# A change to a kernel

A Trainium2 kernel in raw Bass. Each change is traced through the code before it is run; then its result is given, and at the end why.

## The inputs

From the reference program:

~~~python
D_MODEL = 1024
BATCH = 1
SEQ = 512
DEPTH = 2
DEC_BATCH = 8
DEC_SEQ = 4
PAST_LEN = 512
PAGE_SIZE = 128
N_MIXERS = 2
N_ATTN_LAYERS = (DEPTH + 1) // 2
N_REC_LAYERS = DEPTH // 2
N_HEADS = 16
HEAD_DIM = D_MODEL // N_HEADS
KV_GROUPS = 2
HEADS_PER_GROUP = N_HEADS // KV_GROUPS
CMP_BLOCK = 32
CMP_STRIDE = 16
CMP_HIDDEN = 256
SEL_BLOCK = 64
SEL_TOPK = 16
WINDOW = 512
Q_BLOCK = 64
NSA_Q_COLS = N_HEADS * HEAD_DIM
NSA_KV_COLS = 6 * KV_GROUPS * HEAD_DIM
NSA_IN_COLS = NSA_Q_COLS + NSA_KV_COLS + 3 * N_HEADS
ATTN_SCALE = HEAD_DIM ** -0.5
FORCE_SCORE = 1e6
NEG_INF = -1e30
D_RNN = D_MODEL
RG_BLOCKS = 4
RG_BLOCK_DIM = D_RNN // RG_BLOCKS
RG_CONV = 4
RG_C = 8.0
D_FF = 3 * D_MODEL
FFN_CONV = 3
D_PLE = 256
ALPHA = (2 * DEPTH) ** 0.25
BETA = (8 * DEPTH) ** -0.25
LN_EPS = 1e-5
kernel_name = 'nsa_rglru_convffn_hybrid_step'
~~~

The reference program's inputs, by name, type and shape:

~~~text
x_prompt: float32 [1, 512, 1024]
x_sample: float32 [8, 4, 1024]
cache_nsa_kv: float32 [1, 40, 128, 4, 2, 64]
cache_nsa_win: float32 [1, 8, 512, 2, 2, 64]
state_rglru_h: float32 [1, 8, 1024]
state_rglru_conv: float32 [1, 8, 3, 1024]
state_ffn_conv: float32 [2, 8, 2, 6144]
page_table: int32 [8, 4]
p_prompt: float32 [2, 1, 512, 256]
p_sample: float32 [2, 8, 4, 256]
nsa_w_in: float32 [1, 1024, 1840]
nsa_w_out: float32 [1, 1024, 1024]
nsa_cmp_pe: float32 [1, 2, 32, 64]
nsa_cmp_w1: float32 [1, 2, 32, 64, 256]
nsa_cmp_b1: float32 [1, 2, 256]
nsa_cmp_w2: float32 [1, 2, 256, 64]
rg_w_in: float32 [1, 1024, 2048]
rg_conv_w: float32 [1, 4, 1024]
rg_conv_b: float32 [1, 1024]
rg_gate_a_w: float32 [1, 4, 256, 256]
rg_gate_a_b: float32 [1, 1024]
rg_gate_x_w: float32 [1, 4, 256, 256]
rg_gate_x_b: float32 [1, 1024]
rg_lambda: float32 [1, 1024]
rg_w_out: float32 [1, 1024, 1024]
ffn_w_up: float32 [2, 1024, 6144]
ffn_conv_w: float32 [2, 3, 6144]
ffn_conv_b: float32 [2, 6144]
ffn_w_down: float32 [2, 3072, 1024]
ln_mix_g: float32 [2, 1024]
ln_mix_b: float32 [2, 1024]
ln_ffn_g: float32 [2, 1024]
ln_ffn_b: float32 [2, 1024]
ple_w_proj: float32 [2, 256, 1024]
ple_w_gate: float32 [2, 1024, 1024]
~~~

## The kernel

This version passes the check below. Parts that the changes do not touch are left out, as marked.

~~~python
from contextlib import ExitStack
import numpy as np
import concourse.bass as bass
from concourse import mybir
F32 = mybir.dt.float32
F32R = mybir.dt.float32r
BF16 = mybir.dt.bfloat16
I32 = mybir.dt.int32
ALU = mybir.AluOpType
ACT = mybir.ActivationFunctionType
AX_X = mybir.AxisListType.X
P = 128
# ... lines 13 to 16 left out
HALF = 272
# ... lines 18 to 83 left out
def build(nc, a, outs):
    ctx = ExitStack()
    with ctx:
# ... lines 87 to 91 left out
        RING_AT = nc.sbuf_base
        RAW_AT = RING_AT - 4 * RAWS * CH
        HI, LO = sb("HI", SLOTS * CH, F32R), sb("LO", SLOTS * CH, F32R)
        XH, XL = sb("XH", OPW, F32R), sb("XL", OPW, F32R)
        GH, GL = sb("GH", OPW, F32R), sb("GL", OPW, F32R)
        X_AT = nc.sbuf_base
        GL_AT = X_AT - 4 * OPW
        GH_AT = GL_AT - 4 * OPW
        X = sb("X", KT * TOK)
        PAR = sb("PAR", NPAR)
        IDENT, ONES = sb("IDENT", P), sb("ONES", P)
        DIAG, DMASK = sb("DIAG", P, F32R), sb("DMASK", P, F32R)
        CMASK = sb("CMASK", 4 * 32)
        SMASK = sb("SMASK", 8)
        SMALL = sb("SMALL", 512)
        CWS = sb("CWS", 16)
        PAGE = sb("PAGE", NB * PAGES, I32, parts=1)
        NA = (nc.sbuf_bytes_remaining if not callable(nc.sbuf_bytes_remaining) else nc.sbuf_bytes_remaining()) // 4 - 8
        ARENA_AT = nc.sbuf_base
        ARENA = sb("ARENA", NA)
        def over(name, base, col, cols):
            return nc.alloc_sbuf_tensor_at(name, [P, cols], F32R, offset=base + 4 * col)[:, :]
        PS = ctx.enter_context(nc.psum_tensor("PS", [P, 8, 512], F32))
        def carve(at, sizes):
            views = []
            for n in sizes:
                views.append(ARENA[:, at:at + n])
                at += n
            assert at <= NA, (at, NA)
            return views, at
        sizes = [8192, 1024, 192, 256, 256, 192, 16, 128, 2048, 1024, 1024, 1024]
        (CACHE, VM, KS, QS, KC, GT, GS, _, KT4, KR, XPR, VH_), at = carve(0, sizes)
        (W2, AT, HS, HPR, GTC), _ = carve(at, [256, 578, 1024, 128, TOK])
        at_kcz, at_kt4 = sum(sizes[:7]), sum(sizes[:8])
# ... lines 126 to 132 stand in the diff
        QF = X[:, 0:NJ * SEQ].rearrange("p (j t) -> p j t", j=NJ)
        QS2 = [t[:, 0:NJ * SEQ].rearrange("p (j t) -> p j t", j=NJ) for t in (GH, GL)]
        PCH = [GH[:, 4096:4608], over("PCH1", ARENA_AT, at + 2048, 512)]
        PCL = [[GL[:, 4096:4352], GL[:, 4352:4608]], [over("PCL1", X_AT, 4096, 256), XH[:, 4352:4608]]]
        def shares(name, base, col, kts):
            return over(name, base, col, 2 * kts * 512).rearrange("p (r k q) -> p r k q", r=2, k=kts)
        PTSH = [shares("PTSH0", RING_AT, 4096, 2), shares("PTSH1", RING_AT, 0, 4)]
        PTSL = [shares("PTSL0", RING_AT, 6144, 2), shares("PTSL1", X_AT, 0, 4)]
        CACHE1 = [nc.alloc_sbuf_tensor_at(name, [P, 4096], F32, offset=base)[:, :]
                  for name, base in (("SEL1", GH_AT), ("WIN1", GL_AT))]
        KEPT = [[CACHE[:, 0:4096], CACHE[:, 4096:8192]], CACHE1]
        def kept(hb, r):
            return KEPT[hb][r].rearrange("p (b n c) -> p b n c", b=4, n=PAGES)
        PT2 = [t.rearrange("p (r k) -> p r k", r=2) for t in (XPR, KR)]
        OS2 = [VH_[:, 0:P], VH_[:, P:2 * P]]
        OTMP = VH_[:, 512:704]
        PTM2 = [KT4[:, 1024 + 384 * e:1408 + 384 * e].rearrange("p (r q) -> p r q", r=3) for e in range(2)]
        PMS2 = [KT4[:, 512 * e:512 * e + 512] for e in range(2)]
        (PP, SQ, RS, LT, PRAW), at_ln = carve(0, [KT * TOK, 2 * TOK, TOK, 2 * TOK, 2 * TOK])
        (EXT, CV, G1, PR, ST, CS), _ = carve(at_ln, [4 * U, 4 * U, U, TOK, 48 * 16, 48 * 18])
        (MP, XS2, DELTA), _ = carve(16160, [TOK, TOK, TOK])
        SQ8 = [PP[:, k * TOK:(k + 1) * TOK] for k in range(KT)]
        EV = (SQ[:, 0:TOK], SQ[:, TOK:2 * TOK])
        XSUM_ = LT[:, TOK:2 * TOK]
        (REC, RR, VV, REXT, RCV, RTM, LAST), _ = carve(0, [KT * TOK, KT * TOK, KT * TOK, 2 * UR, UR, 2 * TOK, 8 * 36])
        def t3(ap, n=KT):
            return ap.rearrange("p (k t) -> p k t", k=n)
        X3, PP3, REC3, RR3, VV3 = t3(X[:, :]), t3(PP), t3(REC), t3(RR), t3(VV)
        XH3, XL3 = t3(XH[:, 0:KT * TOK]), t3(XL[:, 0:KT * TOK])
        GH3, GL3 = t3(GH[:, 0:KT * TOK]), t3(GL[:, 0:KT * TOK])
        OPERANDS = ((XH, XL, XH3, XL3), (GH, GL, GH3, GL3))
        def with_params(buf):
            return buf[:, 0:KT * 2 * DW].rearrange("p (k h t) -> p k h t", k=KT, h=2)
        def par(name, k=0, n=1):
# ... lines 167 to 194 left out
        kv_out, qk_hi, qk_lo, vcz_clear = sem("kv_out"), sem("qk_hi"), sem("qk_lo"), sem("vcz_clear")
        pc_scaled = sem("pc_scaled")
        ps_ready = sem("ps_ready")
        win_landed = sem("win_landed")
        hid_sum, hid_ready, w2_done, w2_took = sem("hid_sum"), sem("hid_ready"), sem("w2_done"), sem("w2_took")
        tr_done, tr_took = sem("tr_done"), sem("tr_took")
        out_dma, gate_dma = sem("out_dma"), sem("gate_dma")
        sc_done, sc_masked, pc_ready = sem("sc_done"), sem("sc_masked"), sem("pc_ready")
        s_done, negmax_ready, p_ready = sem("s_done"), sem("negmax_ready"), sem("p_ready")
        c_ready = sem("c_ready")
        pt_done, pt_act, pt_dve, pv_done = sem("pt_done"), sem("pt_act"), sem("pt_dve"), sem("pv_done")
        o_ready, ot_done, ot_hi, ot_lo = sem("o_ready"), sem("ot_done"), sem("ot_hi"), sem("ot_lo")
        mean_done, sq_ready, var_done = sem("mean_done"), sem("sq_ready"), sem("var_done")
        shift_done, shift_took, d_ready = sem("shift_done"), sem("shift_took"), sem("d_ready")
        delta_ready, x_biased = sem("delta_ready"), sem("x_biased")
        dg_hi, dg_lo, gb_ready, ev_ready = sem("dg_hi"), sem("dg_lo"), sem("gb_ready"), sem("ev_ready")
        r0_ready, n_ready = sem("r0_ready"), sem("n_ready")
        v_ready, xs_ready, pair_ready = sem("v_ready"), sem("xs_ready"), sem("pair_ready")
        ext_free, old_in, tap0_done, gelu_done = (sem("ext_free"), sem("old_in"),
                                                                      sem("tap0_done"), sem("gelu_done"))
        prod_done = sem("prod_done")
        ph_ready, pl_ready = sem("ph_ready"), sem("pl_ready")
        y_ready = sem("y_ready")
        rec_ready, m_ready, lam_ready, sp_ready = sem("rec_ready"), sem("m_ready"), sem("lam_ready"), sem("sp_ready")
        sig_ready, a_ready, sqrt_ready, h_ready = (sem("sig_ready"), sem("a_ready"), sem("sqrt_ready"),
                                                          sem("h_ready"))
        IN_COUNT = {name: 8 * n for n, name in enumerate(("x", "ln1_0", "x1", "ln1_1"))}
        MID_COUNT = {"ffn0": 1, "ln2_0": 25, "rec": 33, "gated": 41, "ffn1": 49, "ln2_1": 73}
        XS_PER_LN, FUSED = 8, 3
        PROD0 = (2, 2 + 24 + 8 + 2)
        GATED0 = 26
        EXT0 = (4, 4 + 48 + 4)
        def group(n):
            m = (n % 8) // 2
            return (3 - n // 8 if n % 2 else n // 8), 4 * (m // 2), m % 2
        def unit(u):
            i, j0, gg = group(u // 4)
            return i, j0 + u % 4, gg
# ... lines 233 to 242 stand in the diff
            FIRST_BLOCK.append(n_blocks)
            n_blocks += 1 if narrow(u) else 2
            if u in CMP_TRANS_AT:
                CMP_BLOCK_AT[CMP_TRANS_AT[u]] = n_blocks
                n_blocks += 1
        FIRST_BLOCK += [n_blocks + v for v in range(5)]
        def blocks_done(u):
            return FIRST_BLOCK[u] + (1 if narrow(u) else 2)
        def scores_of(u, r=None):
            w = P * (unit(u)[0] + 1)
            if narrow(u):
                both = PS[:, 2 * (u % 2), 0:2 * w].rearrange("p (r k) -> p r k", r=2)
            else:
                both = PS[:, 2 * (u % 2):2 * (u % 2) + 2, 0:w]
            return both if r is None else both[:, r, :]
        def sums_of(n):
            gg = group(n)[2]
            return PS[64 * gg:64 * gg + 64, 6 + n % 2, :].rearrange("p (j t) -> p j t", j=4)
        def heads_of(x, n):
            i, j, gg = group(n)
            c0 = (i // 2) * HALF + P * (i % 2)
            return x[64 * gg:64 * gg + 64, j:j + 4, c0:c0 + P]
        def side_by_side(dst, u, r):
            at = dst[:, :, 0:unit(u)[0] + 1, (u % 4) * P:(u % 4 + 1) * P]
            return at if r is None else at[:, r]
        def block_of(u, r, m):
            w = P * (unit(u)[0] + 1)
            if r is None:
                return PS[:, 4 + m % 2, 0:2 * w].rearrange("p (r k t) -> p r k t", r=2, t=P)
            return PS[:, 4 + m % 2, 0:w].rearrange("p (k t) -> p k t", t=P)
        def blocks_of(u):
            return [(FIRST_BLOCK[u], None)] if narrow(u) else [(FIRST_BLOCK[u] + r, r) for r in range(2)]
        def small_scores(v):
            return PS[:, 7, 384:480] if v % 2 else PS[:, 6, 0:96]
# ... lines 277 to 368 left out
        def _(pool):
# ... lines 370 to 378 left out
            chain.did(g.memset(IDENT[:, :], 0.0))
# ... lines 380 to 385 left out
            chain.did(g.affine_select(out=IDENT[:, :], in_=IDENT[:, :], compare_op=ALU.not_equal, fill=1.0, base=0,
# ... lines 387 to 398 left out
            chain.did(g.tensor_copy(DIAG[:, :], IDENT[:, :]))
# ... lines 400 to 414 left out
            pool.dma_start(outs["kt4"], KT4).then_inc(kv_out, 16)
# ... lines 416 to 501 left out
        def _(act):
# ... lines 503 to 530 left out
            for n in range(15):
# ... lines 532 to 538 left out
                elif n < 6:
                    at = {2: 0, 3: 2, 4: 1, 5: 3}[n] * SEQ
                    chain.did(s.activation(KT4[:, at:at + SEQ].rearrange("p (h t) -> p h t", h=2),
# ... lines 542 to 571 left out
            for n in range(8):
# ... lines 573 to 599 left out
                if n == 4:
# ... lines 601 to 604 left out
                    for gg in range(2):
                        for x in range(2):
                            s.activation(KKH[64 * x:64 * x + 64, gg, :], KT4[64 * gg:64 * gg + 64, 0:1024],
                                         ACT.Copy).then_inc(qk_hi, 1)
                    act.wait_ge(tr_done, 2)
                    for r in (32, 64):
                        ins = s.activation(VM[r:r + 4, :].rearrange("p (h c) -> p h c", h=2), PS[r:r + 4, 4:6, :], ACT.Copy)
                        if r == 32:
                            chain.did(ins)
                    ins.then_inc(tr_took, 1)
            def compressed_values():
                act.wait_ge(w2_done, 2)
                act.wait_ge(vcz_clear, 1)
                for r in range(4):
                    ins = s.activation(VCZ[32 * r:32 * r + 32, 64 * r:64 * r + 64],
                                       PS[32 * r:32 * r + 32, 5, 64 * (r % 2):64 * (r % 2) + 64], ACT.Copy)
                    if r < 3:
                        chain.did(ins)
                ins.then_inc(w2_took, 1)
            def compressed_sampled():
                vm = VM[0:32, :].rearrange("p (h c) -> p h c", h=2)
                chain.did(s.activation(vm[:, 0, :], PS[0:32, 1, :], ACT.Copy))
                s.activation(vm[:, 1, :], PS[0:32, 3, :], ACT.Copy).then_inc(w2_took, 1)
                act.wait_ge(w2_took, 3)
                s.activation(SMALL[:, 509:510], SMALL[:, 1:2], ACT.Copy).then_inc(phase_end, 1)
            P4 = PB.rearrange("p (u r k) -> p u r k", u=2, r=2)
            def exps(u):
                w = P * (unit(u)[0] + 1)
                act.wait_ge(negmax_ready, u + 1)
                if u >= 2:
                    act.wait_ge(pt_done, blocks_done(u - 2))
                else:
                    act.wait_ge(w2_done, 2)
                for r in range(2):
                    c = 2 * (u % 2) + r
                    ins = s.activation(P4[:, u % 2, r, 0:w], scores_of(u, r), ACT.Exp,
                                       bias=SMALL[:, 16 + c:17 + c], accum_out=SMALL[:, 64 + c:65 + c])
                    if r == 0:
                        chain.did(ins)
# ... lines 644 to 650 stand in the diff
                s.activation(PCH[c % 2], PS[:, 4 + m % 2, :], ACT.Copy).then_inc(pt_act, 1)
            def out_hi(n):
                act.wait_ge(pv_done, n + 1)
                s.activation(heads_of(XH3, n), sums_of(n), ACT.Copy).then_inc(ot_hi, 1)
            cmp_exp(0)
            compressed_values()
            exps(0)
            exps(1)
            compressed_sampled()
            for u in range(64):
                n = u // 4
                if u % 4 == 0 and n >= 2:
                    out_hi(n - 2)
                for m, r in blocks_of(u):
                    act.wait_ge(pt_done, m + 1)
                    s.activation(side_by_side(PTSH[n % 2], u, r), block_of(u, r, m), ACT.Copy).then_inc(pt_act, 1)
                if u in CMP_TRANS_AT:
# ... lines 668 to 675 stand in the diff
                u = 64 + v
                nm, _, sm, _ = maxima(v)
                act.wait_ge(negmax_ready, u + 1)
                act.wait_ge(pt_done, blocks_done(62 + v) if v < 2 else transposed(u - 1))
                for r in range(2):
                    chain.did(s.activation(P4[:, u % 2, r, :], PS[:, 2 * (u % 2) + r, :], ACT.Exp,
                                           bias=nm[:, 1 + r:2 + r], accum_out=sm[:, 1 + r:2 + r]))
                    reg = fresh(PMS2[v % 2], r + 1)
                    chain.did(s.activation(reg, reg, ACT.Exp, bias=nm[:, 1 + r:2 + r], accum_out=sm[:, 3 + r:4 + r]))
                reg = fresh(PMS2[v % 2], 0, 32)
                s.activation(reg, reg, ACT.Exp, bias=nm[:, 0:1], accum_out=sm[:, 0:1]).then_inc(p_ready, 1)
            def sample_copy(v):
                act.wait_ge(pt_done, transposed(65 + v))
                if v >= 2:
                    act.wait_ge(pv_done, 16 + v - 1)
                s.activation(PT2[v % 2][:, 1, :], PS[:, 5, :], ACT.Copy).then_inc(pt_act, 1)
            def sample_out_hi(hb):
                act.wait_ge(ot_done, hb + 1)
                xo = XH3[:, :, hb * HALF + HP:(hb + 1) * HALF].rearrange("p j (b s) -> p b j s", b=4)
                s.activation(xo, sample_out(hb).rearrange("p (b j s) -> p b j s", b=4, j=NJ), ACT.Copy).then_inc(ot_hi, 1)
            sample_exps(0)
            sample_exps(1)
            sample_copy(0)
            act.wait_ge(pv_done, 16)
            splits.cap = C0["w_out"] + 2
            splits.after(O0["w_out"] - 1)
            sample_copy(1)
            sample_exps(2)
            sample_exps(3)
            sample_copy(2)
            sample_copy(3)
            splits.cap = N_CHUNKS
            splits.after(O0["w_out"] - 1)
            sample_out_hi(0)
# ... lines 710 to 743 left out
            def tail(layer):
# ... lines 745 to 750 left out
                def tap_source(m):
# ... lines 752 to 759 left out
                    else:
                        src, bias = banks(o), ZERO
# ... lines 762 to 843 left out
            s.activation(SMALL[:, 40:48], SMALL[:, 40:48], ACT.Exp, scale=-1.0).then_inc(sp_ready, 1)
# ... lines 845 to 873 left out
            for n in range(8):
                s.activation(RR3[:, n, :], RR3[:, n, :], ACT.Exp, scale=SMALL[:, 48 + n:49 + n]).then_inc(a_ready, 1)
# ... lines 876 to 893 left out
        def _(dve):
# ... lines 895 to 912 left out
                    for gg in range(2):
                        ins = v.tensor_tensor(cached(dst, b, gg), CR[:, b * PAGES:(b + 1) * PAGES, kv, 8 * gg:8 * gg + 8],
                                              cached(hi, b, gg).bitcast(F32), ALU.subtract)
                        if b < NB - 1 or gg == 0:
                            chain.did(ins)
                ins.then_inc(cs_lo, 1)
            def cmp_lo_prompt(kv, hi, dst, piece):
                dve.wait_ge(cs_hi, piece + 1)
                view = lambda t: t[:, :].rearrange("p (m c) -> p m c", m=8)[:, :, 512:OPR]
                for gg in range(2):
                    cols = slice(gg * 32, gg * 32 + 32)
                    chain.did(v.tensor_tensor(view(dst)[:, :, cols],
                                              XPR[:, kv * 512 + gg * 256:kv * 512 + gg * 256 + 256]
                                              .rearrange("p (m c) -> p m c", m=8),
                                              view(hi)[:, :, cols].bitcast(F32), ALU.subtract))
                v.tensor_tensor(view(dst)[:, :, 64:66], par("pe", kv * 16, 16).rearrange("p (m c) -> p m c", m=8),
                                view(hi)[:, :, 64:66].bitcast(F32), ALU.subtract).then_inc(cs_lo, 1)
            for n in range(15):
                dve.wait_ge(tile_done, n + 1)
                splits.after(n)
                if n == 6:
                    cmp_lo(0, GH, GL, 0)
                if n == 9:
                    cmp_lo_prompt(0, GH, GL, 1)
            cmp_lo(1, XH, XL, 2)
            cmp_lo_prompt(1, XH, XL, 3)
            dve.wait_ge(par_landed, 32)
            dve.wait_ge(consts_ready, 1)
            chain.did(v.memset(HS[:, :], 0.0))
            chain.did(v.memset(HPR[:, :], 0.0))
            chain.sync()
            def q_lo(at):
                for j in range(at, at + 4, 2):
                    for gg in range(2):
# ... lines 947 to 958 stand in the diff
                mx = SMALL[:, 176:192]
                chain.did(v.tensor_reduce(mx, sc3, AX_X, ALU.max))
                chain.sync()
                v.tensor_tensor(sc3, sc3, mx.unsqueeze(2).to_broadcast([P, 16, 32]), ALU.subtract)\
                    .then_inc(sc_masked, 1)
            for n in range(8):
                kv, hh = n // 4, (n // 2) % 2
                o = O0["cmp"] + n
                b = 2 * (o % 2)
                if n % 2:
                    dve.wait_ge(tile_done, o + 1)
                    dve.wait_ge(act_took, taken(o - 1)[1])
                    if n == 5:
                        dve.wait_ge(w2_done, 1)
                    rows = lambda ap: ap.rearrange("p (r c) -> p r c", c=32)
                    chain.did(v.tensor_tensor(rows(HS[:, hh * 512:hh * 512 + CUT])[:, :, 0:NC],
                                              rows(AT[:, 0:CUT])[:, :, 0:NC],
                                              rows(PS[:, b, 0:CUT])[:, :, 1:32], ALU.add))
                    chain.did(v.tensor_tensor(rows(HS[:, hh * 512 + CUT:(hh + 1) * 512])[:, :, 0:NC],
                                              rows(AT[:, CUT:512])[:, :, 0:NC],
                                              rows(PS[:, b + 1, 0:512 - CUT])[:, :, 1:32], ALU.add))
                    chain.did(v.tensor_tensor(rows(HPR[:, hh * 64:(hh + 1) * 64])[:, :, 0:NC],
                                              rows(AT[:, 512:576])[:, :, 0:NC],
                                              rows(PS[:, b + 1, 512 - CUT:576 - CUT])[:, :, 1:32], ALU.add))
                    bt = SMALL[:, 8 + n // 2:9 + n // 2]
                    chain.did(v.tensor_tensor(bt, AT[:, 576:577], PS[:, b + 1, 577 - CUT:578 - CUT], ALU.add))
                    chain.sync()
                    v.tensor_tensor(bt, bt, par("cmp_b1", n // 2), ALU.add).then_inc(hid_sum, 1)
                    dve.wait_ge(hid_sum, n // 2 + 1)
                    v.memset(SMALL[:, 6:7], 0.0).then_inc(dve_took, 1)
                splits.after(o)
                if n == 3:
                    q_lo(0)
                    dve.wait_ge(w2_took, 1)
# ... lines 993 to 997 left out
                    dve.wait_ge(tr_took, 1)
                    dve.wait_ge(kv_out, 32)
                    hv = lambda ap: ap.rearrange("p (h c) -> p h c", h=2)
                    sub_lo(hv(VL), PS[:, 6:8, :], hv(VH), qk_lo)
                if n == 4:
                    q_lo(4)
                if n == 6:
                    cmp_mask(0)
                if n == 5:
                    dve.wait_ge(qk_hi, 4)
                    for gg in range(2):
                        rows = slice(64 * gg, 64 * gg + 64)
                        for x in range(2):
                            sub_lo(KKL[64 * x:64 * x + 64, gg, :], KT4[rows, 0:1024], KKH[rows, gg, :], qk_lo)
                    dve.wait_ge(qk_lo, 17)
                    v.tensor_copy(VCZ, ZERO.to_broadcast([P, 512])).then_inc(vcz_clear, 1)
            def compressed_values():
                dve.wait_ge(w2_took, 2)
                for r in range(4):
                    v.tensor_tensor(VCZ[32 * r:32 * r + 32, 256 + 64 * r:320 + 64 * r],
                                    PS[32 * r:32 * r + 32, 5, 64 * (r % 2):64 * (r % 2) + 64],
                                    VCZ[32 * r:32 * r + 32, 64 * r:64 * r + 64].bitcast(F32), ALU.subtract).then_inc(qk_lo, 1)
            g0 = GT[:, 0:48].rearrange("p (h r) -> p h r", r=3)[:, :, 0:1]
            dve.wait_ge(dve_took, 4)
            chain.did(v.tensor_scalar(g0, g0, SMALL[:, 0:1], None, ALU.mult))
            v.memset(SMALL[:, 6:7], 0.0).then_inc(phase_end, 1)
            SCL = SMALL[:, 168:174]
            P4 = PB.rearrange("p (u r k) -> p u r k", u=2, r=2)
            def neg_max(u):
                dve.wait_ge(s_done, u + 1)
                nm = SMALL[:, 16 + 2 * (u % 2):18 + 2 * (u % 2)]
                v.tensor_reduce(nm, scores_of(u), AX_X, ALU.max, negate=True)\
                    .then_inc(negmax_ready, 1)
            def one_over_sum(u):
                dve.wait_ge(p_ready, u + 1)
# ... lines 1033 to 1039 stand in the diff
                chain.sync()
                chain.did(v.reciprocal(sm, sm))
                chain.sync()
                chain.did(v.tensor_tensor(sm, sm, GT[:, 48 * i:48 * i + 48].rearrange("p (h r) -> p h r", r=3)[:, :, 0],
                                          ALU.mult))
                chain.sync()
                v.tensor_tensor(sc3, sc3, sm.unsqueeze(2).to_broadcast([P, 16, 32]), ALU.mult).then_inc(pc_scaled, 1)
            def cmp_lo_part(c):
                m = CMP_BLOCK_AT[c]
                dve.wait_ge(pt_act, m + 1)
                for jq in range(2):
                    cols = slice(256 * jq, 256 * jq + 256)
                    ins = v.tensor_tensor(PCL[c % 2][jq], PS[:, 4 + m % 2, cols], PCH[c % 2][:, cols].bitcast(F32),
                                          ALU.subtract)
                    if jq == 0:
                        chain.did(ins)
                ins.then_inc(pt_dve, 1)
# ... lines 1057 to 1069 stand in the diff
                    out_lo(n - 2)
                if u < 62:
                    neg_max(u + 2)
                for m, r in blocks_of(u):
                    dve.wait_ge(pt_act, m + 1)
                    sub_lo(side_by_side(PTSL[n % 2], u, r), block_of(u, r, m), side_by_side(PTSH[n % 2], u, r), pt_dve)
                if u in CMP_TRANS_AT:
                    cmp_lo_part(CMP_TRANS_AT[u])
                if u < 62:
                    one_over_sum(u + 2)
                if u in CMP_MASK_AT:
                    cmp_mask(CMP_MASK_AT[u])
                if u in CMP_SCALE_AT:
                    cmp_scale(CMP_SCALE_AT[u])
            out_lo(14)
            out_lo(15)
            for e in range(2):
                chain.did(v.memset(PMS2[e], 0.0))
            chain.sync()
            def sample_max(x):
                u = 64 + x
                nm, nm2, _, _ = maxima(x)
                pms, mb = PMS2[x % 2], small_scores(x)
                dve.wait_ge(s_done, u + 1)
                if x >= 2:
                    dve.wait_ge(pt_done, transposed(u - 1))
                w0 = PS[:, 2 * (u % 2) + 1, 0:4]
                chain.did(v.tensor_tensor(w0, w0, SMASK[:, 4:8], ALU.add))
                chain.did(v.tensor_copy(pms[:, 0:32], mb[:, 0:32]))
                for r in (1, 2):
                    chain.did(v.tensor_tensor(fresh(pms, r), mb[:, 32 * r:32 * r + 4], SMASK[:, 0:4], ALU.add))
                chain.sync()
                chain.did(v.memset(pms[:, NC:NC + 1], NEG))
                chain.did(v.tensor_reduce(nm[:, 1:3], PS[:, 2 * (u % 2):2 * (u % 2) + 2, :], AX_X, ALU.max, negate=True))
                chain.did(v.tensor_reduce(nm2, pms[:, 160:480].rearrange("p (r c) -> p r c", r=2)[:, :, 0:4], AX_X, ALU.max,
# ... lines 1105 to 1108 left out
            def sample_copy(x):
                dve.wait_ge(pt_done, transposed(65 + x))
# ... lines 1111 to 1137 left out
            def sample_out_lo(hb):
                dve.wait_ge(ot_hi, 16 + hb + 1)
                xo = lambda t: t[:, :, hb * HALF + HP:(hb + 1) * HALF].rearrange("p j (b s) -> p b j s", b=4)
                sub_lo(xo(XL3), sample_out(hb).rearrange("p (b j s) -> p b j s", b=4, j=NJ), xo(XH3), ot_lo)
# ... lines 1142 to 1171 left out
            def param_columns(layer):
                bh, bl = OPERANDS[1 - layer][0:2]
                for i, name in enumerate(("ln_mg", "ln_mb")):
                    col = lambda t: with_params(t)[:, :, :, HALF + i:HALF + i + 1].rearrange("p k h t -> p k (h t)")
                    src = par(f"{name}{layer}", 0, KT).unsqueeze(2).to_broadcast([P, KT, 2])
                    chain.did(v.tensor_copy(col(bh), src))
                    chain.sync()
                    v.tensor_tensor(col(bl), src, col(bh).bitcast(F32), ALU.subtract).then_inc(gb_ready, 1)
# ... lines 1180 to 1526 left out
        def _(pe):
            mm, tr = nc.tensor.matmul, nc.tensor.transpose
# ... lines 1529 to 1533 left out
            def tile(o, c, ks, xh, xl, x0, rows=P, t=None, each=None, width=HALF):
# ... lines 1535 to 1538 left out
                for n, k in enumerate(ks):
# ... lines 1540 to 1551 left out
            def cmp_scores(c):
                i = CMP_BLOCKS[c]
                for j in range(NJ):
                    for gg in range(2):
                        for x in range(2):
                            ins = mm(PS[:, 6 + c % 2, 64 * j + 32 * gg:64 * j + 32 * gg + 32],
                                     QS2[gg][:, j, i * P:(i + 1) * P], KCD[:, x, gg, :], start=x == 0, stop=x == 1)
                ins.then_inc(sc_done, 1)
            for n in range(8):
# ... lines 1561 to 1572 left out
                            ins = mm(PS[:, b + 1, 0:OPR - CUT], w, x[:, m * OPR + CUT:(m + 1) * OPR],
                                     start=first, stop=last)
                ins.then_inc(tile_done, 1)
                if n == 3:
                    pe.wait_ge(hid_ready, 2)
                    pe.wait_ge(w2_landed, 16)
                    for gg in range(2):
                        for hh in range(2):
                            mm(PS[64 * gg:64 * gg + 64, 4, 0:256], W2[:, hh * 64:hh * 64 + 64],
                               HS[:, hh * 512 + gg * 256:hh * 512 + gg * 256 + 256], start=hh == 0, stop=hh == 1)
                    for gg in range(2):
                        for hh in range(2):
                            ins = mm(PS[64 * gg:64 * gg + 64, 5, 0:32], W2[:, hh * 64:hh * 64 + 64],
                                     HPR[:, hh * 64 + gg * 32:hh * 64 + gg * 32 + 32], start=hh == 0, stop=hh == 1)
                    ins.then_inc(w2_done, 1)
                    pe.wait_ge(consts_ready, 1)
                    for i in range(4):
                        c0 = (i // 2) * HALF + P * (i % 2)
                        tr(PS[:, 5, 64 + 48 * i:112 + 48 * i], GTC[0:48, c0:c0 + P], IDENT[0:48, 0:48])
                    for r in range(2):
                        for kt in range(4):
                            ins = tr(PS[:, 6 + r, kt * P:(kt + 1) * P],
                                     KT4[:, (2 + r) * SEQ + kt * P:(2 + r) * SEQ + (kt + 1) * P], IDENT[:, :])
                    ins.then_inc(tr_done, 1)
                if n == 4:
                    pe.wait_ge(w2_took, 1)
                    pe.wait_ge(qk_lo, 8)
                    for row, tl in ((32, 3), (64, 5)):
                        for b in range(NB):
                            ins = mm(PS[row:row + 4, 4 + b // 4, (b % 4) * P:(b % 4 + 1) * P],
                                     KS[:, tl * 32 + 4 * b:tl * 32 + 4 * b + 4], IDENT[:, :], start=True, stop=True)
                    ins.then_inc(tr_done, 1)
                if n == 6:
                    pe.wait_ge(q_split, 8)
                    pe.wait_ge(qk_lo, 13)
# ... lines 1608 to 1613 stand in the diff
                for b in range(NB):
                    for gg in range(2):
                        for hh in range(2):
                            mm(PS[0:32, 1 + 2 * (b // 4), (b % 4) * P + gg * HD:(b % 4) * P + gg * HD + HD],
                               HS[:, hh * 512 + gg * 256 + b * 32:hh * 512 + gg * 256 + b * 32 + 32],
                               W2[:, 128 + hh * 64:128 + hh * 64 + 64], start=hh == 0, stop=hh == 1)
                for r in range(4):
                    for gg in range(2):
                        for hh in range(2):
                            ins = mm(PS[32 * r:32 * r + 32, 5, gg * HD:gg * HD + HD],
                                     HPR[:, hh * 64 + gg * 32:hh * 64 + gg * 32 + 32],
                                     W2[:, 128 + hh * 64:128 + hh * 64 + 64], start=hh == 0, stop=hh == 1)
                ins.then_inc(w2_done, 1)
            P4 = PB.rearrange("p (u r k) -> p u r k", u=2, r=2)
            def scores(u):
                i, j, gg = unit(u)
                w = P * (i + 1)
                q = QS2[gg][:, j, i * P:(i + 1) * P]
                at = scores_of(u)
                if u >= 2:
                    pe.wait_ge(p_ready, u - 1)
                for r in (slice(0, 2),) if narrow(u) else (0, 1):
                    k4 = lambda t: t[:, gg, :].rearrange("p (r k) -> p r k", r=2)[:, r, 0:w]
                    mask = DMASK[:, :].unsqueeze(1).to_broadcast([P, 2, P]) if narrow(u) else DMASK[:, :]
                    mm(at[:, r, :], q, k4(KKH), start=True, stop=False)
                    mm(at[:, r, :], q, k4(KKL), start=False, stop=False)
                    ins = mm(at[:, r, w - P:w], DIAG[:, :], mask, start=False, stop=True)
                ins.then_inc(s_done, 1)
            def trans(u, r, m):
                for x, rr in enumerate((0, 1) if r is None else (r,)):
                    kts = unit(u)[0] + 1
                    for kt in range(kts):
                        at = (x * kts + kt) * P
                        ins = tr(PS[:, 4 + m % 2, at:at + P], P4[:, u % 2, rr, kt * P:(kt + 1) * P], IDENT[:, :])
                return ins
            def cmp_trans(c):
                m = CMP_BLOCK_AT[c]
# ... lines 1651 to 1657 stand in the diff
                if n == 0:
                    pe.wait_ge(qk_lo, 21)
# ... lines 1660 to 1667 stand in the diff
                for e in range(2):
                    for m, (v0, pc) in enumerate(((0, hi), (256, hi), (0, lo))):
                        mm(at[:, :, e, :], VCZ[:, v0 + P * e:v0 + P * e + P],
                           pc.rearrange("p (b t) -> p b t", b=2), start=m == 0 and e == 0, stop=False)
            def values(n, quarter):
                at = PS[:, 6 + n % 2, :]
                blocks = [(r, kt) for r in range(2) for kt in range(group(n)[0] + 1)]
                lo, hi = len(blocks) * quarter // 4, len(blocks) * (quarter + 1) // 4
                if quarter == 0:
                    pe.wait_ge(pt_dve, blocks_done(4 * n + 3))
                for x in range(lo, hi):
                    r, kt = blocks[x]
                    vs = slice(r * SEQ + kt * P, r * SEQ + kt * P + P)
                    for m, (vv, pt) in enumerate(((VH, PTSH[n % 2]), (VL, PTSH[n % 2]), (VH, PTSL[n % 2]))):
                        ins = mm(at, vv[:, vs], pt[:, r, kt, :], start=False, stop=x == len(blocks) - 1 and m == 2)
                if quarter == 3:
                    ins.then_inc(pv_done, 1)
            def query(hb, gg, bb):
                return QS[64 * gg:64 * gg + 64, 32 * (4 * hb + bb):32 * (4 * hb + bb) + 32]
            def cached_scores(hb):
                pe.wait_ge(cache_landed[hb], 16 * (20 - 4 * hb))
                if hb:
                    pe.wait_ge(win_landed, 64)
                pe.wait_ge(p_ready, 64 + 2 * hb)
                for r in range(2):
                    for bb in range(4):
                        for gg in range(2):
                            mm(PS[32 * bb:32 * bb + 32, 2 * gg + r, :].rearrange("p (n c) -> p n c", n=PAGES),
                               query(hb, gg, bb), kept(hb, r)[64 * gg:64 * gg + 64, bb, :, 0:P], start=True, stop=True)
            def other_scores(x):
                hb, gg = x // 2, x % 2
                rows = slice(64 * gg, 64 * gg + 64)
                for bb in range(4):
                    b = 4 * hb + bb
# ... lines 1702 to 1709 left out
            def sample_trans(x):
# ... lines 1711 to 1714 left out
                for r in range(2):
                    for kt in range(4):
                        tr(PS[:, 4 + r, kt * P:(kt + 1) * P], P4[:, u % 2, r, kt * P:(kt + 1) * P], IDENT[:, :])
                for r in range(3):
                    ins = tr(probs_t()[:, r, :], PMS2[x % 2][:, P * r:P * r + 96], IDENT[:, :])
                ins.then_inc(pt_done, 1)
            def sample_values(x):
# ... lines 1722 to 1725 left out
                pe.wait_ge(o_ready, x)
                ptm = PTM2[x % 2]
                seqs = [(slice(32 * bb, 32 * bb + 32), slice((4 * hb + bb) * P + gg * HD, (4 * hb + bb) * P + gg * HD + HD))
                        for bb in range(4)]
                for r in range(3):
                    for out, cols in seqs:
                        ins = mm(cached_sums(x)[out, r, :], ptm[0:96, r, out], VM[0:96, cols], start=True, stop=r == 0)
                    if r:
                        for n in range(PAGES):
                            for bb, (out, cols) in enumerate(seqs):
                                ins = mm(cached_sums(x)[out, r, :], PT2[x % 2][:, r - 1, n * P + 32 * bb:n * P + 32 * bb + 32],
                                         kept(hb, r - 1)[:, bb, n, P + gg * HD:P + gg * HD + HD], start=False, stop=n == PAGES - 1)
                ins.then_inc(pv_done, 1)
            def sample_turn(hb):
                pe.wait_ge(o_ready, 2 * hb + 2)
                tr(sample_out(hb), OS2[hb], IDENT[:, :]).then_inc(ot_done, 1)
            compressed()
            pe.wait_ge(qk_hi, 4)
            pe.wait_ge(qk_lo, 17)
            wait_taken(pe, O0["cmp"] + 7)
            scores(0)
            scores(1)
            for u in range(64):
                n = u // 4
                if u == 2:
                    pe.wait_ge(w2_took, 3)
                if u < 62:
                    scores(u + 2)
                for m, r in blocks_of(u):
                    pe.wait_ge(ps_ready, 2 * u + 2 if r is None else 2 * u + r + 1)
                    if m >= 2:
                        pe.wait_ge(pt_dve, m - 1)
                    trans(u, r, m).then_inc(pt_done, 1)
                if u in CMP_TRANS_AT:
# ... lines 1760 to 1768 stand in the diff
            for quarter in range(4):
                values(15, quarter)
            pe.wait_ge(ot_lo, 15)
            other_scores(0)
            pe.wait_ge(ot_lo, 16)
            other_scores(1)
            sample_trans(0)
            sample_values(0)
            sample_trans(1)
            cached_scores(1)
            pe.wait_ge(pt_dve, transposed(66))
            other_scores(2)
            pe.wait_ge(o_ready, 1)
            other_scores(3)
            sample_trans(2)
            sample_values(1)
            sample_trans(3)
            sample_values(2)
            sample_turn(0)
            sample_values(3)
            sample_turn(1)
            pe.wait_ge(ot_lo, 18)
            def stat(bank, src, first, last):
                for h in range(2):
                    ins = mm(PS[:, bank + h, 0:HALF], ONES[:, :], src[:, h * HALF:(h + 1) * HALF], start=first, stop=last)
                return ins
            def squares(idx, p):
                pe.wait_ge(pair_ready, 4 * idx + p + 1)
                stat(6, SQ8[2 * p], p == 0, p == 3).then_inc(var_done, 1)
            def beside(idx, n):
                if n == 2:
                    pe.wait_ge(xs_ready, XS_PER_LN * idx + 1)
                    if idx:
                        pe.wait_ge(n_ready, 8 * idx)
# ... lines 1803 to 1879 left out
def lay_out(x):
# ... lines 1881 to 1907 left out
    col = lambda v: v.reshape(-1, P).T
    cols = []
    for i in (0, 1):
        taps = np.concatenate([z["ffn_conv_w"][i], z["ffn_conv_b"][i][None]], axis=0)
        cols += [channels(taps.T), col(z["ln_mix_g"][i]), col(z["ln_mix_b"][i]),
                 col(z["ln_ffn_g"][i]), col(z["ln_ffn_b"][i])]
    pe = z["nsa_cmp_pe"][0].reshape(2, 2, 8, 2, HD).transpose(3, 4, 0, 2, 1).reshape(P, 32)
    cols += [col(z["rg_conv_w"][0].reshape(-1)), col(z["rg_conv_b"][0]), col(z["rg_gate_a_b"][0]), col(z["rg_gate_x_b"][0]),
             col(z["rg_lambda"][0]), col(z["nsa_cmp_b1"][0].reshape(-1)), pe,
# ... lines 1917 to 1975 left out
~~~

## The check

Each version is built for the chip and then run in the instruction-level simulator with its race detector on. The run must end, and the outputs must be finite and agree with the reference within bounds. A version can fail by a data race, a semaphore race, a deadlock, NaN or inf, wrong values, a read of memory that it has not written, or a refusal by the build. The simulator fills memory that was never written with NaN and refuses most reads of bytes that still belong to an earlier tile.

## Change 1, to the kernel above

~~~diff
--- before.py
+++ after.py
@@ -126,7 +126,9 @@
         KKH = over("KKH", RAW_AT, 0, 2048).rearrange("p (g k) -> p g k", g=2)
         KKL = over("KKL", ARENA_AT, at_kt4 + 2048, 2048).rearrange("p (g k) -> p g k", g=2)
         VH, VL = over("VH", ARENA_AT, at_kt4 + 4096, 1024), over("VL", ARENA_AT, at_kt4 + 1024, 1024)
-        SC, ZERO = KT4[:, 0:512], SMALL[:, 499:500]
+        ZERO = SMALL[:, 499:500]
+        SC4 = [nc.alloc_sbuf_tensor_at(f"SC{c}", [P, 512], F32, offset=RING_AT + 4 * col)[:, :]
+               for c, col in enumerate((5632, 7680, 4608))] + [KT4[:, 0:512]]
         VCZ = over("VCZ", ARENA_AT, at_kt4 + 512, 512)
         KCD = over("KCD", ARENA_AT, at_kcz, 128).rearrange("p (x g c) -> p x g c", x=2, g=2)
         (PB,), _ = carve(at, [2048])
@@ -233,10 +235,10 @@
         def narrow(u):
             return unit(u)[0] < 2
         CMP_BLOCKS = (0, 3, 1, 2)
-        CMP_SCORES_AT = {4 * 6 + 1: 2, 4 * 7 + 1: 3}
         CMP_TRANS_AT = {1: 0, 4 * 1 + 1: 1, 4 * 7 + 1: 2, 4 * 8 + 1: 3}
-        CMP_MASK_AT = {2: 1, 4 * 6 + 1: 2, 4 * 7 + 1: 3}
-        CMP_SCALE_AT = {3: 1, 4 * 6 + 2: 2, 4 * 7 + 2: 3}
+        CMP_EXP_AT = {0: 1, 1: 2, 3: 3}
+        CMP_MASK_AT = {2: 3}
+        CMP_SCALE_AT = {1: 1, 4: 2, 6: 3}
         FIRST_BLOCK, CMP_BLOCK_AT = [], {}
         n_blocks = 0
         for u in range(64):
@@ -644,7 +646,7 @@
                 ins.then_inc(p_ready, 1)
             def cmp_exp(c):
                 act.wait_ge(sc_masked, c + 1)
-                s.activation(SC, SC, ACT.Exp).then_inc(pc_ready, 1)
+                s.activation(SC4[c], SC4[c], ACT.Exp).then_inc(pc_ready, 1)
             def cmp_hi_part(c):
                 m = CMP_BLOCK_AT[c]
                 act.wait_ge(pt_done, m + 1)
@@ -668,8 +670,8 @@
                     cmp_hi_part(CMP_TRANS_AT[u])
                 if u < 62:
                     exps(u + 2)
-                if u in CMP_MASK_AT:
-                    cmp_exp(CMP_MASK_AT[u])
+                if u in CMP_EXP_AT:
+                    cmp_exp(CMP_EXP_AT[u])
             out_hi(14)
             out_hi(15)
             def sample_exps(v):
@@ -947,12 +949,10 @@
                         dve.wait_ge(q_split, j + gg + 1)
                         rows, other = slice(64 * gg, 64 * gg + 64), slice(64 - 64 * gg, 128 - 64 * gg)
                         sub_lo(QS2[gg][other, j:j + 2, :], QF[rows, j:j + 2, :], QS2[gg][rows, j:j + 2, :], qk_lo)
-            sc3 = SC.rearrange("p (h c) -> p h c", c=32)
+            sc3_of = [t.rearrange("p (h c) -> p h c", c=32) for t in SC4]
             def cmp_mask(c):
-                i = CMP_BLOCKS[c]
+                i, sc3 = CMP_BLOCKS[c], sc3_of[c]
                 dve.wait_ge(sc_done, c + 1)
-                if c:
-                    dve.wait_ge(pt_done, CMP_BLOCK_AT[c - 1] + 1)
                 chain.did(v.tensor_tensor(sc3, PS[:, 6 + c % 2, :].rearrange("p (h c) -> p h c", c=32),
                                           CMASK[:, 32 * i:32 * i + 32].unsqueeze(1).to_broadcast([P, 16, 32]), ALU.add))
                 chain.sync()
@@ -1033,7 +1033,7 @@
                 v.reciprocal(SMALL[:, 160 + 2 * (u % 2):162 + 2 * (u % 2)],
                              SMALL[:, 64 + 2 * (u % 2):66 + 2 * (u % 2)]).then_inc(c_ready, 1)
             def cmp_scale(c):
-                i = CMP_BLOCKS[c]
+                i, sc3 = CMP_BLOCKS[c], sc3_of[c]
                 dve.wait_ge(pc_ready, c + 1)
                 sm = SMALL[:, 192:208]
                 chain.did(v.tensor_reduce(sm, sc3, AX_X, ALU.add))
@@ -1057,13 +1057,15 @@
             def out_lo(n):
                 dve.wait_ge(ot_hi, n + 1)
                 sub_lo(heads_of(XL3, n), sums_of(n), heads_of(XH3, n), ot_lo)
+            cmp_mask(1)
             neg_max(0)
             neg_max(1)
             chain.sync()
             cmp_scale(0)
             one_over_sum(0)
+            one_over_sum(1)
+            cmp_mask(2)
             compressed_values()
-            one_over_sum(1)
             for u in range(64):
                 n = u // 4
                 if u % 4 == 0 and n >= 2:
@@ -1608,6 +1610,8 @@
                     cmp_scores(0)
                 if n == 7:
                     cmp_scores(1)
+                    pe.wait_ge(sc_masked, 1)
+                    cmp_scores(2)
             def compressed():
                 pe.wait_ge(hid_ready, 4)
                 pe.wait_ge(tr_took, 2)
@@ -1651,7 +1655,7 @@
                 pe.wait_ge(pc_scaled, c + 1)
                 pe.wait_ge(pt_dve, m - 1)
                 for n in range(4):
-                    ins = tr(PS[:, 4 + m % 2, n * P:(n + 1) * P], SC[:, n * P:(n + 1) * P], IDENT[:, :])
+                    ins = tr(PS[:, 4 + m % 2, n * P:(n + 1) * P], SC4[c][:, n * P:(n + 1) * P], IDENT[:, :])
                 ins.then_inc(pt_done, 1)
             def cmp_values(n):
                 c = 2 * (n // 8) + n % 2
@@ -1660,8 +1664,8 @@
                 pe.wait_ge(pt_dve, CMP_BLOCK_AT[c] + 1)
                 if n >= 2:
                     pe.wait_ge(ot_lo, n - 1)
-                if n in (6, 7):
-                    pe.wait_ge(sc_masked, n - 3)
+                if n < 2:
+                    pe.wait_ge(sc_masked, n + 3)
                 jq = group(n)[1] // 4
                 at = PS[:, 6 + n % 2, :].rearrange("p (b e t) -> p b e t", b=2, e=2)
                 hi, lo = PCH[c % 2][:, 256 * jq:256 * jq + 256], PCL[c % 2][jq]
@@ -1760,9 +1764,9 @@
                     cmp_trans(CMP_TRANS_AT[u])
                 if n:
                     values(n - 1, u % 4)
-                if u in CMP_SCORES_AT:
-                    pe.wait_ge(ot_lo, n - 1)
-                    cmp_scores(CMP_SCORES_AT[u])
+                if u == 0:
+                    pe.wait_ge(sc_masked, 2)
+                    cmp_scores(3)
                 if u % 4 == 3:
                     cmp_values(n)
             cached_scores(0)
~~~

### Trace

1. The hunks in order.
 - `SC`, formerly `KT4[:, 0:512]`, becomes `SC4`: three F32 views at ring columns 5632, 7680 and 4608, plus `KT4[:, 0:512]`.
 - The schedule tables change. `CMP_SCORES_AT` goes, `CMP_EXP_AT` comes, and the mask and scale units move earlier.
 - `cmp_exp` takes `SC4[c]`, and its call in the ACT loop goes by `CMP_EXP_AT`.
 - `cmp_mask` takes a per-block `sc3` and loses its `pt_done` wait.
 - `cmp_scale` takes a per-block `sc3`.
 - The DVE prologue gains masks 1 and 2, and `one_over_sum(1)` moves ahead of `compressed_values()`.
 - On PE, `cmp_scores(2)` is added at n == 7, `cmp_trans` reads `SC4[c]`, `cmp_values` gets new `sc_masked` waits, and `cmp_scores(3)` is placed at u == 0.

2. Which bytes do the new views share? `PTSH0` holds ring columns 4096..6143 as (r, k, q) with k = 2. Its kt = 1 parts are 4608..5119 (r = 0) and 5632..6143 (r = 1). `PTSL0` holds 6144..8191, with kt = 1 parts at 6656..7167 and 7680..8191. So SC0, SC1 and SC2 are three of the four kt = 1 parts, each exactly 512 wide.
 `PTSH[n % 2]` uses index 0 for even n, where `group(n)` gives i = n // 8. For n = 0, 2, 4, 6, i is 0, and `side_by_side` touches `0:unit(u)[0] + 1`, which is kt 0 only. kt = 1 is first written at n = 8, u = 32. `PTSH1` is at 0..4095, disjoint. No overlap before u = 32.

3. Are the views read out by u = 32? `CMP_TRANS_AT` puts block 0 at u = 1, block 1 at u = 5, block 2 at u = 29 and block 3 at u = 33. At u = 32, ACT waits `act.wait_ge(pt_done, m + 1)` for a transpose that PE issues after the one at u = 29, and the Trainium skill's TensorE page states that matmuls complete in program order. DVE's write to `PTSL0` follows `pt_act`. Block 3, the only one still live, sits in `KT4`. The lifetimes at the far end are ordered.

4. What of the near end, where the ring still holds weights? SC0 is written by DVE at n == 6 of the cmp tiles, with tile 7 possibly still being multiplied. The write waits `sc_done` >= 1, and PE issues `cmp_scores(0)` after tile 6's matmuls, so tiles through 6 have been read. Only tile 7's slot matters.
 `SLOTS`, `CH` and the slot formula are left out. Reading the overlay (`PTSH1` 0..4095, `PTSH0`/`PTSL0` 4096..8191) as four 1024-column slots in HI and four in LO, and counting 15 tiles before the cmp ones, tile 7 is tile 22, slot 2, LO columns 6144..7167. The one kt = 1 part that falls there, 6656, is the one not used. SC0 at 5632 falls in slot 1, that of tile 6.
 Could a later chunk be split there? The existing `PTSH0`/`PTSL0` writes at u = 0 touch every LO slot in that geometry, and `splits.cap = C0["w_out"] + 2` is raised only after the loop, so w_out chunks do not occupy the ring here. SC1 and SC2 are written after `sc_done` 2 and 3, past tile 7. The printed lines support the placement, with the slot formula unseen.

5. KT4[:, 0:512] for block 3: mask 3 runs at u = 2. Its old readers were the output DMA and the KKH/KKL splits. DVE waited `kv_out` 32 at n == 3 and `qk_hi` 4 at n == 5, and made KKL itself, with `qk_lo` 17 awaited. VCZ begins at 512. `PMS2` reuses the bytes after the loop, past the u = 33 transpose. Closed.

6. PSUM banks 6 and 7. `cmp_scores(c)` writes 6 + c % 2.
 - Scores 0 go to bank 6. Mask 0 reads them and gives `sc_masked` = 1, and PE waits for 1 before scores 2 overwrite bank 6.
 - Scores 1 go to bank 7. Mask 1 in the DVE prologue gives 2, and PE at u == 0 waits for 2 before scores 3.
 - Mask 2 gives 3, and `cmp_values(0)` at u = 3 waits n + 3 = 3 before writing bank 6.
 - Mask 3 at u = 2 gives 4, and `cmp_values(1)` at u = 7 waits 4 for bank 7.
 - For n >= 2 the `ot_lo` wait remains. The dropped wait for n = 6, 7 guarded scores that have moved away.

 Each overwrite follows its reader's completion.

7. Does a cycle arise? PE n = 7 needs `sc_masked` 1, which DVE gives at n == 6 after `sc_done` 1, already issued. In the DVE prologue, mask 1 needs `sc_done` 2; `neg_max(0)` and `neg_max(1)` need scores 0 and 1; `cmp_scale(0)` needs `pc_ready` 1.
 `one_over_sum(1)` needs `p_ready` 2. ACT reaches `exps(1)` after its `compressed_values`, which needs `w2_done` 2 and `vcz_clear`; both are earlier. DVE's own `compressed_values` now comes after this, and only `cmp_values(0)` needs its `qk_lo` 21. Mask 2 needs `sc_done` 3, issued at n == 7. No link points forward.

8. Loop counts.
 - ACT u = 0 runs exp 1 (`sc_masked` 2), u = 1 runs exp 2 (3), and u = 3 runs exp 3 (4, from DVE u = 2, which needs `sc_done` 4 from PE u = 0).
 - DVE scale 1 at u = 1 needs `pc_ready` 2 from ACT u = 0; scale 2 at u = 4 needs 3 from u = 1; scale 3 at u = 6 needs 4 from u = 3.
 - Transposes at u = 1, 5, 29 and 33 need `pc_scaled` 1 to 4.

 All increments come in block order, so no count is met by the wrong block.

9. Does `mx` at `SMALL[:, 176:192]` race, now that masks come closer together? Mask 1's reduce rewrites `mx` after mask 0's last subtract read it. Before that reduce, mask 1 does its first tensor_tensor with `chain.did` and then `chain.sync()`. The Trainium skill's PSUM page calls the VectorE queue strict FIFO, and that wait falls on an instruction behind the subtract. The same shape protects masks 2 and 3. `sm` at 192:208 is rewritten by scale 1 only after `pc_ready` 2 and a whole unit's further waits. Removing the `pt_done` wait is harmless, because each block has its own buffer.

10. Operands: `QS2` and `KCD` for blocks 1 and 2 are the ones already waited for by `q_split` 8 and `qk_lo` 13. They are read sooner than before, so no later overwrite matters. The views are plain SBUF F32 for DVE, ACT and transpose, with the same type and width as before. Each is written by its mask before the exp reads it.

11. Weighing: the riskiest new access is DVE's write of SC0 at ring column 5632 while tile 7 may still be running. `dve.wait_ge(sc_done, c + 1)` closes it for tiles through 6, and the slot arithmetic keeps it clear of tile 7, with the slot formula unseen. The banks, counts and lifetimes all close. The forecast is a pass, with the leftover doubt on that slot map.

Verdict before the run: it passes the check (chance of passing: 84 in 100).

### Result

The version failed with a data race.

~~~text
PsumBankConflict: PSUM bank conflict (core 0): PE WRITE(PS) and the earlier DVE READ(PS) both use PSUM bank 5, partitions 0-31, and nothing orders them: the earlier instruction is DVE instruction #133 and engine PE is only synchronized with DVE instructions through #129.
Prior Instruction I-5094 : DVE TensorTensor wait:S[w2_took]>=2 out=[dt.float32r@VCZ_56_set+256:[[512, 32], [1, 64]]] in=[dt.float32@PS_set+2560:[[4096, 32], [1, 64]], dt.float32@VCZ_56_set:[[512, 32], [1, 64]]] op=AluOpType.subtract  update:S[qk_lo]++1
Current Instruction I-9538 :  PE Matmult wait:S[ps_ready]>=4 out=[dt.float32@PS_set+2560:[[4096, 128], [1, 128]]] in=[dt.float32@IDENT_set:[[128, 128], [1, 128]], dt.float32@ARENA_set+16400:[[18096, 128], [1, 128]]] start_tensor_calc=True stop_tensor_calc=True is_transpose=True tile_size=(128, 128) tile_position=(0, 0) 
~~~

## Trying a fix

The message sets PE's transpose into `PS` bank 5 against DVE #133, the first subtract of `compressed_values()`: it waits `w2_took` >= 2 and reads bank 5, partitions 0-31. PE's `ps_ready` >= 4 is `2 * u + 2` at u = 1; `FIRST_BLOCK[1]` is 1, so `4 + m % 2` is bank 5. With m < 2, no `pt_dve` wait applies. PE's knowledge of DVE ends at #129. Mask 2 has three instructions, #130-132, so #129 is the reciprocal of `one_over_sum(1)`. Its `c_ready` likely feeds `ps_ready` through left-out lines. The change moved that reciprocal ahead of the bank 5 reads; formerly it followed them and covered them. The repair must put all four subtracts before the signal that releases u = 1. Restoring the two calls' order does this without another wait. The next bank 5 transposes follow in PE order; the masks use banks 6 and 7, with their own waits.

~~~diff
--- before.py
+++ after.py
@@ -1064,7 +1064,7 @@
             cmp_scale(0)
             one_over_sum(0)
+            compressed_values()
             one_over_sum(1)
             cmp_mask(2)
-            compressed_values()
             for u in range(64):
                 n = u // 4
~~~

`c_ready` for u = 1 now follows every bank 5 read, as in the passing kernel, so `ps_ready` >= 4 covers them. No cycle appears: `w2_took` 2 comes from ACT after `w2_done` 2, without needing `one_over_sum(1)`. Mask 2 still runs before the loop and gives `sc_masked` 3, and all counts stay. The remaining risk is a later fault hidden so far, chiefly the reuse of ring columns at u = 32; the printed waits order it. Chance of passing: 86 in 100.

The patched version passed the check.

The pass confirms that placing the four subtracts before the reciprocal of `one_over_sum(1)` orders the reads; the patched version was not run on a chip. It cures the fault and keeps the new buffers and schedule. It gives up only the earlier places of `one_over_sum(1)` and `cmp_mask(2)`, which now stand behind the `w2_took` wait and the four subtracts. A `qk_lo` 21 wait on PE before unit 1's transposes would order the same reads without moving either call, so the reorder is not the only repair. The step from `c_ready` to `ps_ready` rests on left-out lines, as the try's "likely" says.

## Why change 1 failed

The deciding rule is that a write to a PSUM bank must be ordered after another engine's earlier reads of that bank in the same quadrants. `qk_lo` 21, the count that directly covers the reads, is awaited only in `cmp_values(0)`, at u = 3. The Trainium skill's PSUM page adds that a TensorE write and a VectorE access to one bank and quadrant at once raise `PSUM_COLLISION` and can return wrong data. A chip would be exposed too, and the transpose could overwrite the values before DVE reads them.

The trace in hindsight. Step 7 went wrong. It noticed that "DVE's own `compressed_values` now comes after this, and only `cmp_values(0)` needs its `qk_lo` 21", but asked only about deadlock and about who consumes `VCZ`. It did not ask who next writes the bank being read.

Step 6 is headed "PSUM banks 6 and 7", and no step visited bank 5. Step 11 then claimed that the banks all close, which is false.

The printed lines show the gap: `PS[32 * r:32 * r + 32, 5, ...]` on DVE against `PS[:, 4 + m % 2, at:at + P]` in `trans`, with `if m >= 2` skipping the `pt_dve` wait. The diff lists the removed line `one_over_sum(1)` right after `compressed_values()`, so the lost order could be read there.

The slot map in step 4 remains inferred. The patched version keeps the same placements, and its pass settles them only for the simulator's check.

To carry over. When an instruction whose semaphore releases another engine is moved earlier on its queue, list the reads and writes it used to follow and check that the released engine's next conflicting access still waits for them. In PSUM, any access by another engine to the same bank and quadrant conflicts. In SBUF, an access to the same bytes conflicts where at least one of the two is a write.
